# A change to a kernel

A Trainium2 kernel in raw Bass. Each change is traced through the code before it is run; then its result is given, and at the end why.

## The inputs

From the reference program:

~~~python
D_MODEL = 1024
BATCH = 1
SEQ = 1024
DEPTH = 1
CHUNK = 64
EPS = 1e-6
SSD_HEADS = 16
SSD_HEAD_DIM = 64
SSD_INNER = SSD_HEADS * SSD_HEAD_DIM
SSD_GROUPS = 4
SSD_HPG = SSD_HEADS // SSD_GROUPS
SSD_STATE = 128
SSD_CONV = 4
SSD_CONV_CH = SSD_INNER + 2 * SSD_GROUPS * SSD_STATE
HG_HEADS = 8
HG_KDIM = 128
HG_VDIM = 128
HG_K = HG_HEADS * HG_KDIM
HG_V = HG_HEADS * HG_VDIM
MIX_WIDTH = SSD_INNER + HG_V
IN_SIZES = (SSD_INNER, SSD_CONV_CH, SSD_HEADS, HG_K, HG_K, HG_V, HG_V)
IN_COLS = SSD_INNER + SSD_CONV_CH + SSD_HEADS + 2 * HG_K + 2 * HG_V
PEER_HEADS = 8
PEER_KEYS = 128
PEER_EXPERTS = PEER_KEYS * PEER_KEYS
PEER_TOPK = 16
PEER_QDIM = 256
PEER_HALF = PEER_QDIM // 2
PEER_BLOCK = 128
kernel_name = "hymba_ssd_hgrn2_peer_block"
_drawn_inputs = setup_inputs
def setup_inputs(seed: int = 0) -> dict:
    key = jax.random.key(seed)
    ks = jax.random.split(key, 20)
    f32 = jnp.float32
    nrm = lambda k, shape, sc: jax.random.normal(k, shape, f32) * sc
    dt0 = jnp.exp(jax.random.uniform(ks[4], (DEPTH, SSD_HEADS), f32, np.log(1e-3), np.log(1e-1)))
    return {
        "x": nrm(ks[0], (BATCH, SEQ, D_MODEL), 1.0),
        "ln_mix_w": 1.0 + nrm(ks[1], (DEPTH, D_MODEL), 0.05),
        "w_in": nrm(ks[2], (DEPTH, D_MODEL, IN_COLS), D_MODEL ** -0.5),
        "conv_w": nrm(ks[3], (DEPTH, SSD_CONV, SSD_CONV_CH), SSD_CONV ** -0.5),
        "conv_b": nrm(ks[5], (DEPTH, SSD_CONV_CH), 0.02),
        "dt_bias": dt0 + jnp.log(-jnp.expm1(-dt0)),
        "a_log": jnp.log(jax.random.uniform(ks[6], (DEPTH, SSD_HEADS), f32, 1.0, 16.0)),
        "d_skip": 1.0 + nrm(ks[7], (DEPTH, SSD_HEADS), 0.1),
        "ssd_norm_w": 1.0 + nrm(ks[8], (DEPTH, SSD_INNER), 0.05),
        "lb_logits": 1.0 + nrm(ks[9], (DEPTH + 1, HG_K), 0.1),
        "hg_norm_w": 1.0 + nrm(ks[10], (DEPTH, HG_V), 0.05),
        "w_out": nrm(ks[11], (DEPTH, MIX_WIDTH, D_MODEL), MIX_WIDTH ** -0.5),
        "ln_ffn_w": 1.0 + nrm(ks[12], (DEPTH, D_MODEL), 0.05),
        "w_query": nrm(ks[13], (DEPTH, D_MODEL, PEER_HEADS * PEER_QDIM), D_MODEL ** -0.5),
        "sub_keys": nrm(ks[14], (DEPTH, PEER_HEADS, 2, PEER_KEYS, PEER_HALF), PEER_HALF ** -0.5),
        "u_table": nrm(ks[15], (DEPTH, PEER_EXPERTS, D_MODEL), D_MODEL ** -0.5),
        "v_table": nrm(ks[16], (DEPTH, PEER_EXPERTS, D_MODEL), 0.5),
        "ln_final_w": 1.0 + nrm(ks[17], (D_MODEL,), 0.05),
    }
def setup_inputs(seed=0):
    import zlib
    import numpy as np
    out = dict(_drawn_inputs(seed))
    spreads = {}
    factors = {'lb_logits': 4.035}
    for name, (base, spread) in spreads.items():
        noise = np.random.default_rng([zlib.crc32(name.encode()), seed]).standard_normal(out[name].shape)
        drawn = base * np.exp(spread * noise) if base else spread * noise
        out[name] = __import__('jax').numpy.asarray(drawn.astype(out[name].dtype))
    for name, factor in factors.items():
        out[name] = (out[name] * factor).astype(out[name].dtype)
    return out
~~~

## The kernel

This version passes the check below. Parts that the changes do not touch are left out, as marked.

~~~python
from contextlib import ExitStack
import concourse.bass as bass
from concourse import mybir
ALU = mybir.AluOpType
ACT = mybir.ActivationFunctionType
AX = mybir.AxisListType
F32 = mybir.dt.float32
U32 = mybir.dt.uint32
P = 128
SEQ, D = 1024, 1024
NB = SEQ // P
KT = D // P
EPS = 1e-6
HALF, HC = SEQ // 2, NB // 2
GROUPS, HPG, HD = 4, 4, 64
XW = HPG * HD
# ... lines 17 to 31 left out
PH, TOPK, KEYS = 8, 16, 128
# ... lines 33 to 35 left out
DB = NB // 2
DU, GU = PH * DB, PH * (NB - DB)
UNITS = DU + GU
DS, STEPS = DU // 2, UNITS // 2
GE = 8
NG = KEYS // GE
SLOTS = 2 * GE
PAIRS = GU * TOPK // 2
ROWS = GU * TOPK
UNIT = TOPK // 2
# ... lines 46 to 51 stand in the diff
class Own:
    def __init__(self, eng, sem, per=0):
        self.eng, self.sem, self.per, self.base, self.n = eng, sem, per, 0, 0
    def at(self, i):
        self.base, self.n = i * self.per, 0
    def done(self, ins):
        self.step(ins)
        self.wait()
    def step(self, ins):
        ins.then_inc(self.sem, 1)
# ... lines 62 to 110 left out
def input_norm(nc, x, ln_w, w_ssd, C, hnT, w_group, group_in):
    with ExitStack() as ctx:
        def sb(name, shape, dt=F32):
            return ctx.enter_context(nc.sbuf_tensor("nrm_" + name, shape, dt))
        primed, spent = [], []
        def plain_sem(name):
            spent.append(ctx.enter_context(nc.semaphore("nrm_" + name)))
            return spent[-1]
        def sem(name):
            primed.append(plain_sem(name))
            return primed[-1]
# ... lines 122 to 126 left out
        BANKS = 4
        ps = ctx.enter_context(nc.psum_tensor("nrm_ps", [P, BANKS, 512], F32))
# ... lines 129 to 135 left out
        block = ctx.enter_context(nc.Block())
        @block.sync
        def _(sp):
            for b in range(NB):
                sp.dma_start(xs[:, b, :], xd[:, b, :]).then_inc(x_in[b], 16)
                if b == 0:
                    prime(sp, primed)
                    sp.dma_start(lnw[:], ln_w).then_inc(w_in, 16)
            for i, part in enumerate(SSD_PARTS):
                sp.dma_start(w_group[:, :, part], w_ssd[0, :, :, part]).then_inc(group_in[i], 16)
        @block.gpsimd
        def _(pool):
            constants(nc, pool, C, filled, cut, ident_ready)
        @block.scalar
        def _(act):
            for half in range(2):
                for b in range(HC * half, HC * (half + 1)):
                    act.wait_ge(x_in[b], 16)
                    if b >= 1:
                        act.wait_ge(squared, past(b))
                    nc.scalar.activation(sq[:], xs[:, b, :], ACT.Square, accum_out=ss[:, b:b + 1]).then_inc(squared, 1)
                hb = slice(HC * half, HC * (half + 1))
                act.wait_ge(meaned, past(half + 1))
                nc.scalar.activation(rs[:, hb], ss[:, hb], ACT.Sqrt).then_inc(rooted, 1)
            act.wait_ge(w_in, 16)
            for n in range(2 * KT):
                act.wait_ge(turned, past(n + 1))
                half, k = n // KT, n % KT
                nc.scalar.activation(hnT[:, half, k, :], ps[:, n % BANKS, :], ACT.Copy,
                                     scale=lnw[:, k:k + 1]).then_inc(stored, 1)
        @block.vector
        def _(dve):
            for half in range(2):
                hb = slice(HC * half, HC * (half + 1))
                dve.wait_ge(squared, past(HC * (half + 1)))
                nc.vector.tensor_scalar(ss[:, hb], ss[:, hb], 1.0 / D, EPS, ALU.mult, ALU.add).then_inc(meaned, 1)
                dve.wait_ge(rooted, past(half + 1))
                nc.vector.reciprocal(rs[:, hb], rs[:, hb]).then_inc(inverse, 1)
                dve.wait_ge(inverse, past(half + 1))
                for b in range(HC * half, HC * (half + 1)):
                    nc.vector.tensor_scalar(xs[:, b, :], xs[:, b, :], rs[:, b:b + 1], None, ALU.mult).then_inc(scaled, 1)
        @block.tensor
        def _(pe):
            pe.wait_ge(ident_ready, 1)
            for n in range(2 * KT):
                half, k = n // KT, n % KT
                pe.wait_ge(scaled, past(HC * (half + 1)))
                if n >= BANKS:
                    pe.wait_ge(stored, past(n - BANKS + 1))
                for j in range(HC):
                    mm = nc.tensor.transpose(ps[:, n % BANKS, j * P:(j + 1) * P],
                                             xs[:, HC * half + j, k * P:(k + 1) * P], C["ident"][:])
                mm.then_inc(turned, 1)
# ... lines 189 to 195 left out
def ssd(nc, w, w_in, w_ssd, par, w_hg, C, hnT, Y, spent):
    with ExitStack() as ctx:
        def sb(name, shape, dt=F32):
            return ctx.enter_context(nc.sbuf_tensor("ssd_" + name, shape, dt))
        primed = []
        def plain_sem(name):
            return ctx.enter_context(nc.semaphore("ssd_" + name))
        def sem(name):
            primed.append(plain_sem(name))
            return primed[-1]
# ... lines 206 to 251 left out
        block = ctx.enter_context(nc.Block())
# ... lines 253 to 257 left out
        def _(sp):
            prime(sp, primed)
            sp.dma_start(pr[:], par).then_inc(par_in, 16)
            for s in spent:
                sp.sem_clear(s)
            for kt in range(KT):
                sp.dma_start(first_weights(Y, kt), w_hg[0, :, kt, :]).then_inc(head_in, 16)
            with sp.Fori(1, GROUPS) as u:
                for i, part in enumerate(SSD_PARTS):
                    sp.wait_ge(piece_made, past(u * 2 * SSD_PIECES - (SSD_PIECES - 2 * i - 1 if i < CT else 0)))
                    sp.dma_start(w[:, :, part], w_ssd[bass.ds(u, 1), :, :, part].rearrange("o p k c -> p (o k) c")
                                 ).then_inc(w_in[i], 16)
        @block.gpsimd
        def _(pool):
            nc.gpsimd.memset(raw[:, 0, :, 0:PAD], 0.0).then_inc(padded, 1)
            with pool.Fori(0, GROUPS) as u:
                for c in range(NB):
                    if c % HC == 0:
                        pool.wait_ge(dt_ready, past(u * 2 + c // HC + 1))
                    pool.wait_ge(stage_a, past(u * NB + c))
                    nc.gpsimd.tensor_tensor(awide[:], a[:, c, :].unsqueeze(2).to_broadcast([P, HPG, P]),
                                            C["ones"][:].unsqueeze(1).to_broadcast([P, HPG, P]),
                                            ALU.mult).then_inc(wide_ready, 1)
# ... lines 281 to 328 left out
                        nc.tensor.transpose(ps_turn[:, i * P:(i + 1) * P], xc[:, i, cols(c)], C["ident"][:])
# ... lines 330 to 422 left out
        def _(dve):
# ... lines 424 to 481 left out
            def body(u, last):
                pu = pr[:, bass.ds(u, 1), :].rearrange("p o c -> p (o c)")
                for c in range(NB):
# ... lines 485 to 513 left out
                    ins = nc.vector.tensor_tensor(state[:], state[:],
# ... lines 515 to 520 left out
                    own.done(nc.vector.tensor_tensor(y[:], y[:], skip[:], ALU.add))
                    own.done(nc.vector.tensor_tensor(
                        Y[:, c, bass.ds(u * XW, XW)], y[:].rearrange("p r d -> p (r d)"), zs[:, c, :], ALU.mult))
                    dve.sem_inc(chunk_done, 1)
                    if c % HC == HC - 1:
                        own.check()
            dve.wait_ge(a_logged, past(1))
# ... lines 528 to 534 stand in the diff
        primed = []
        def plain_sem(name):
            return ctx.enter_context(nc.semaphore("hg_" + name))
        def sem(name):
            primed.append(plain_sem(name))
            return primed[-1]
        def psum(name, shape):
            return ctx.enter_context(nc.psum_tensor("hg_" + name, shape, F32))
# ... lines 543 to 559 left out
        ss = sb("ss", [P, NB])
        masked = sb("masked", [P, LEVELS + 1, P])
# ... lines 562 to 567 stand in the diff
        ps_o = psum("ps_o", [P, 512])
        ps_state = psum("ps_state", [P, 512])
        w_in, lb_in = [plain_sem(f"w_in{i}") for i in range(len(HG_PARTS))], plain_sem("lb_in")
# ... lines 571 to 575 left out
        span, decayed, weighted = sem("span"), sem("decayed"), sem("weighted")
        stage_a, stage_b, mask_done = sem("stage_a"), sem("stage_b"), sem("mask_done")
# ... lines 578 to 583 stand in the diff
            with eng.Fori(0, HEADS - 1) as u:
                body(u, False)
            body(HEADS - 1, True)
        @block.sync
        def _(sp):
            prime(sp, primed)
            sp.dma_start(lbl[:], lb_logits).then_inc(lb_in, 16)
            for i, part in enumerate(HG_PARTS):
                sp.dma_start(w[:, :, part], w_hg[1, :, :, part]).then_inc(w_in[i], 16)
            with sp.Fori(2, HEADS) as u:
                for i, part in enumerate(HG_PARTS):
# ... lines 595 to 600 stand in the diff
                if half == 0 and p <= 2:
# ... lines 602 to 605 left out
                for kt in range(KT):
                    if p < 2:
                        mm = nc.tensor.matmul(bank, w[:, kt, p * P:(p + 1) * P],
                                              hnT[:, half, kt, :],
                                              start=(kt == 0), stop=(kt == KT - 1))
                    else:
                        mm = nc.tensor.matmul(bank[:, 0:2 * P], hnT[:, half, kt, cols(p - 2)],
                                              w[:, kt, 2 * P:4 * P], start=(kt == 0), stop=(kt == KT - 1))
                mm.then_inc(piece_made, 1)
# ... lines 615 to 627 left out
                    nc.tensor.transpose(ps_turn[:, 0:P], ke[:, cols(c)], C["ident"][:]).then_inc(stage_a, 1)
# ... lines 629 to 642 left out
        def _(act):
# ... lines 644 to 676 left out
            def body(u, last):
                for c in range(NB):
# ... lines 679 to 681 left out
                    nc.scalar.activation(ken[:], ps_turn[:, 0:P], ACT.Copy).then_inc(ken_ready, 1)
# ... lines 683 to 687 left out
                    if last and half == 1:
                        for b in (2 * (c % HC), 2 * (c % HC) + 1):
                            act.wait_ge(y_squared, past(b))
                            nc.scalar.activation(raw_f[:], Y[:, b, 0:D], ACT.Square,
                                                 accum_out=ysq[:, b:b + 1]).then_inc(y_squared, 1)
                    act.wait_ge(o_gated, past(u * NB + c + 1))
                    if c == 0:
                        act.wait_ge(kept, past(u))
# ... lines 696 to 701 stand in the diff
            nc.scalar.activation(lb[:], lb[:], ACT.Sigmoid).then_inc(lb_ready, 1)
            act.wait_ge(lb_ready, past(1))
            nc.scalar.activation(oml[:], lb[:], ACT.Copy, scale=-1.0, bias=1.0).then_inc(lb_ready, 1)
# ... lines 705 to 711 left out
        def _(dve):
# ... lines 713 to 801 left out
def need(eng, sem, count):
    if count > 0:
        eng.wait_ge(sem, count)
class Route:
    def __init__(self, nc, ctx):
        def sb(name, shape, dt=F32):
            return ctx.enter_context(nc.sbuf_tensor("route_" + name, shape, dt))
        def sem(name):
            return ctx.enter_context(nc.semaphore("route_" + name))
# ... lines 811 to 822 left out
        self.count = sb("count", [P, KEYS])
        self.hit = sb("hit", [P, TOPK, NCAND])
        self.neg = sb("neg", [P, 1])
        self.gx = sb("gx", [P, TOPK])
        self.gsum = sb("gsum", [P, 1])
        flat = self.ut[:].rearrange("p s k c -> p (s k c)")
        self.picks = [flat[:, i * DB * P:(i + 1) * DB * P] for i in range(4)]
        self.wk_in = [sem("wk_in0"), sem("wk_in1")]
        self.q_made, self.q_out, self.scores_made, self.scores_out, self.picked = (
# ... lines 832 to 837 stand in the diff
def unit_head(n):
    return n // 2 % PH
def route_keys(nc, dve, own, R, n):
# ... lines 841 to 853 left out
    for p in range(2):
        ins = nc.vector.max_index(R.ix[:, p, 8:16], top[:, p, 8:16], R.sc2[:, p, :])
# ... lines 856 to 858 left out
def route_pairs(nc, dve, own, R, n):
    at = 0
# ... lines 861 to 863 left out
        to = R.ce[:, :, at:at + r * m]
# ... lines 865 to 872 left out
        ins = nc.vector.tensor_tensor(to, rows, keys, ALU.add)
# ... lines 874 to 883 left out
def route_experts(nc, dve, own, R, n, chosen):
    own.now(nc.vector.tensor_tensor(R.hit[:], R.count[:, 0:NCAND].unsqueeze(1).to_broadcast([P, TOPK, NCAND]),
                                    R.placef[:].unsqueeze(2).to_broadcast([P, TOPK, NCAND]), ALU.is_equal))
    own.now(nc.vector.tensor_tensor(R.hit[:], R.hit[:], R.ce[:, 1, :].unsqueeze(1).to_broadcast([P, TOPK, NCAND]),
                                    ALU.mult))
    return nc.vector.tensor_reduce(chosen, R.hit[:], AX.X, ALU.add)
def route_gates(nc, dve, own, R, n, gate):
    dve.wait_ge(R.gates_ready, n + 1)
    own.now(nc.vector.reciprocal(R.gsum[:], R.gsum[:]))
    nc.vector.tensor_scalar(gate, R.gx[:], R.gsum[:], None, ALU.mult).then_inc(R.gated, 1)
class OwnAll:
    def __init__(self, eng, sem):
        self.eng, self.sem, self.n = eng, sem, 0
    def step(self, ins):
        ins.then_inc(self.sem, 1)
        self.n += 1
    def hold(self):
        self.eng.wait_ge(self.sem, self.n)
# ... lines 902 to 908 stand in the diff
        primed = []
        def plain_sem(name):
            return ctx.enter_context(nc.semaphore("mo_" + name))
        def sem(name):
            primed.append(plain_sem(name))
            return primed[-1]
        def psum(name, shape):
            return ctx.enter_context(nc.psum_tensor("mo_" + name, shape, F32))
# ... lines 917 to 919 left out
        yT = sb("yT", [P, MT, P])
# ... lines 921 to 926 stand in the diff
        ps_x = psum("ps_x", [P, 4, P])
        ps_q = psum("ps_q", [P, 2, 2, 2 * P])
        ps_s = psum("ps_s", [P, 2, 2, KEYS])
# ... lines 930 to 932 left out
        HEADS_IN = [[], [], [0, 1, 2], [3, 4, 5], [6, 7, 8], [9, 10, 11], [12, 13, 14], [15]]
# ... lines 934 to 936 left out
        w_in, s_in, x_in = [plain_sem(f"w_in{g}") for g in range(NG)], plain_sem("s_in"), plain_sem("x_in")
# ... lines 938 to 943 left out
        counted, counts_ready = plain_sem("counted"), plain_sem("counts_ready")
        x_turned, x_out, dve_own = plain_sem("x_turned"), plain_sem("x_out"), plain_sem("dve_own")
        xd = x.rearrange("o (b p) d -> p (o b) d", p=P)
        block = ctx.enter_context(nc.Block())
# ... lines 948 to 950 left out
        def _(sp):
            prime(sp, primed)
            sp.dma_start(mw[:], mix_w).then_inc(s_in, 16)
            sp.dma_start(fw[:], ffn_w).then_inc(s_in, 16)
            for g in range(NG):
                ks = slice(g * GRP, (g + 1) * GRP)
                sp.dma_start(w[:, ks, :], w_out[:, ks, :]).then_inc(w_in[g], 16)
            for i in range(2):
                sp.dma_start(wk_of[i], w_route[i]).then_inc(R.wk_in[i], 16)
            for b in range(NB):
                sp.wait_ge(h_ready, past(b))
                sp.dma_start(xr, xd[:, b, :]).then_inc(x_in, 16)
                for i in HEADS_IN[b - 1] if b else []:
                    if i + 2 < DS:
                        sp.wait_ge(R.scores_made, i + 1)
                        sp.dma_start(wk_of[i % 2], w_route[(i + 2) % PH]).then_inc(R.wk_in[i % 2], 16)
        @block.tensor
        def _(pe):
# ... lines 969 to 976 left out
                        mm = nc.tensor.transpose(bank[:, j, :], Y[:, b, k * P:(k + 1) * P], C["ident"][:])
# ... lines 978 to 984 left out
                    mm = nc.tensor.transpose(ps_x[:, j, :], Y[:, b, D + k * P:D + (k + 1) * P], C["ident"][:])
# ... lines 986 to 995 left out
            def query(i):
                pe.wait_ge(R.wk_in[i % 2], 16 * (i // 2 + 1))
                need(pe, R.q_out, i - 1)
                pe.wait_ge(x_out, 4 * (i // PH + 1))
                wq = wk_of[i % 2][:, 0:KT * 2 * P].rearrange("p (k c) -> p k c", k=KT)
                for p in range(2):
                    for k in range(KT):
                        mm = nc.tensor.matmul(ps_q[:, i % 2, p, :], wq[:, k, p * P:(p + 1) * P],
                                              xnT[:, 0, k, i // PH * 2 * P:(i // PH + 1) * 2 * P],
                                              start=(k == 0), stop=(k == KT - 1))
                mm.then_inc(R.q_made, 1)
            def score(i):
# ... lines 1008 to 1010 left out
                for j in range(2):
                    for p in range(2):
                        mm = nc.tensor.matmul(ps_s[:, j, p, :], R.qs[:, p, cols(j)], keys[:, p, :],
# ... lines 1014 to 1016 left out
            for b in range(NB):
                now, late = HEADS_IN[b], late_head(b - 1)
# ... lines 1019 to 1026 left out
                if 1 <= b <= DB:
                    turn_x(b - 1, 1)
                if now:
                    query(now[0])
# ... lines 1031 to 1041 stand in the diff
        def _(act):
            act.wait_ge(s_in, 32)
# ... lines 1044 to 1051 left out
            def x_copy(b, part):
                act.wait_ge(x_turned, 2 * b + part + 1)
                nc.scalar.activation(xnT[:, 0, part * 4:(part + 1) * 4, cols(b)], ps_x[:], ACT.Copy).then_inc(x_out, 1)
# ... lines 1055 to 1104 left out
                    gates(2 * now[1])
# ... lines 1106 to 1117 stand in the diff
            def scale_y(b):
                nc.vector.tensor_scalar(Y[:, b, 0:D], Y[:, b, 0:D], ysq[:, b:b + 1], None, ALU.mult
                                        ).then_inc(ys_scaled, 1)
            def pick_place(n):
                at = unit_block(n) * P + unit_head(n) * TOPK
                return slice(at, at + TOPK)
            def gate_of(n):
                route_gates(nc, dve, own, R, n, R.picks[D_GATE][:, pick_place(n)])
            def route(n):
                route_keys(nc, dve, own, R, n)
# ... lines 1128 to 1134 stand in the diff
            nc.vector.reciprocal(osq[:], osq[:]).then_inc(inverse, 1)
            nc.vector.reciprocal(ysq[:], ysq[:]).then_inc(inverse, 1)
            dve.wait_ge(inverse, past(2))
            scale_y(0)
# ... lines 1139 to 1144 stand in the diff
                dve.wait_ge(product, past(b + 1))
                nc.vector.tensor_tensor(Y[:, b, 0:D], ps_h[:].rearrange("p a c -> p (a c)"), xr,
                                        ALU.add).then_inc(h_ready, 1)
# ... lines 1148 to 1152 left out
                nc.vector.tensor_scalar(ss[:, b:b + 1], ss[:, b:b + 1], 1.0 / D, EPS, ALU.mult,
                                        ALU.add).then_inc(h_meaned, 1)
# ... lines 1155 to 1165 left out
def peer(nc, w_route, u_cols, u_rows, v_rows, fin_w, sel, C, Y, hnT, R, out):
    with ExitStack() as ctx:
        def sb(name, shape, dt=F32):
            return ctx.enter_context(nc.sbuf_tensor("peer_" + name, shape, dt))
        def sem(name):
            return ctx.enter_context(nc.semaphore("peer_" + name))
        def psum(name, shape):
            return ctx.enter_context(nc.psum_tensor("peer_" + name, shape, F32))
# ... lines 1174 to 1176 left out
        mt = sb("mt", [P, 2, SEQ])
# ... lines 1178 to 1184 stand in the diff
        dots = sb("dots", [P, 8])
# ... lines 1186 to 1190 left out
        ps_s = psum("ps_s", [P, 2, 2, KEYS])
        ps_t = psum("ps_t", [P, 4, P])
# ... lines 1193 to 1196 left out
        ut, wk, qs, picks = R.ut, R.wk, R.qs, R.picks
        mflat = mt[:].rearrange("p s c -> p (s c)")
        hot_a = [mflat[:, i * 512:(i + 1) * 512].rearrange("p (q c) -> p q c", q=4) for i in range(2)]
        hot_b = [mflat[:, 1024 + i * 512:1024 + (i + 1) * 512].rearrange("p (q c) -> p q c", q=4) for i in range(2)]
# ... lines 1201 to 1206 left out
        def ht(e, tb=None):
            s = e % GE
            cut = slice(0, 512) if tb is None else cols(tb)
            return Y[:, s // 2, D + s % 2 * 512:D + (s % 2 + 1) * 512][:, cut]
# ... lines 1211 to 1214 left out
        def m_tile(e):
# ... lines 1216 to 1223 stand in the diff
                            [sem(f"v_in{i}") for i in range(2)])
# ... lines 1225 to 1230 left out
        written, dve_own = sem("written"), sem("dve_own")
# ... lines 1232 to 1242 stand in the diff
        def weights_in(i):
            return 16 * (DS // 2 + i - DS + 1)
        def last_slot(b):
            return ((b - DB) // 2 + 1) * 2 * PH * UNIT
        def finish_order(f):
            return DB + f if f < NB - DB else f - (NB - DB)
        FINISH_IN_LOOP = 2
        @block.sync
        def _(sp):
            sp.dma_start(wk[:], w_route[0]).then_inc(R.wk_in[1], 16)
            sp.dma_start(fw[:], fin_w).then_inc(fw_in, 16)
            sp.wait_ge(R.scores_made, DS + 1)
            sp.dma_start(wk[:], w_route[1]).then_inc(R.wk_in[1], 16)
# ... lines 1256 to 1264 stand in the diff
                sp.wait_ge(sel_out[i], sel_stores(i))
            for g in range(NG):
                need(sp, o_made, g * GE)
                sp.dma_start(va[:], vd[:, g * GE:g * GE + GE // 2, :]).then_inc(v_in[0], 16)
                sp.dma_start(vb, vd[:, g * GE + GE // 2:(g + 1) * GE, :]).then_inc(v_in[1], 16)
                for e in range(g * GE + 2, min((g + 1) * GE + 2, KEYS)):
                    sp.wait_ge(s_made, e - 1)
                    sp.dma_start(ut[:, e % 2], u_cols[e]).then_inc(u_in[e % 2], 16)
# ... lines 1273 to 1284 stand in the diff
                pool.indirect_dma_start(ur[:, r % RING, :], None, u_rows,
                                        bass.IndirectOffsetOnAxis(ap=index[:, r // TOPK % 4, r % TOPK:r % TOPK + 1], axis=0)
                                        ).then_inc(got_u[r % RING], 16)
            def v_row(r):
                pool.wait_ge(R.routed, DU + r // TOPK + 1)
                need(pool, comb_done, r - RING + 1)
# ... lines 1291 to 1306 left out
        def _(pe):
            def query(i):
                pe.wait_ge(R.wk_in[1], weights_in(i))
                need(pe, R.q_out, i)
                pe.wait_ge(x_out, 4 * ((i - DS) // PH + 1))
                for p in range(2):
                    for k in range(KT):
                        mm = nc.tensor.matmul(ps_q[:, p, :], wq[:, k, p * P:(p + 1) * P], xg[:, k, :],
                                              start=(k == 0), stop=(k == KT - 1))
                mm.then_inc(R.q_made, 1)
            def score(i):
                pe.wait_ge(R.q_out, i + 1)
                need(pe, R.scores_out, i)
                for j in range(2):
                    for p in range(2):
                        mm = nc.tensor.matmul(ps_s[:, j, p, :], qs[:, p, cols(j)], wkeys[:, p, :],
                                              start=True, stop=True)
                mm.then_inc(R.scores_made, 1)
            def turn_x(r):
# ... lines 1326 to 1332 stand in the diff
                mm.then_inc(x_turned, 1)
            def turn_picks(b):
                pe.wait_ge(split_done, 1)
# ... lines 1336 to 1350 stand in the diff
                    score(DS)
                pe.wait_ge(hot_a_ready, j + 1)
                pe.wait_ge(hot_b_ready, j + 1)
                need(pe, staged, 2 * (j - 1))
                for q in range(4):
                    mm = nc.tensor.matmul(ps_o[:, j % 2, q * P:(q + 1) * P], hot_a[j % 2][:, q, :], hot_b[j % 2][:, q, :],
                                          start=True, stop=True)
                mm.then_inc(sel_made, 1)
            pe.wait_ge(staged, 2 * M_GROUPS)
            for slot in range(PAIRS):
# ... lines 1361 to 1377 left out
                else:
# ... lines 1379 to 1384 left out
                    for j in range(GE):
# ... lines 1386 to 1388 left out
                        mm = nc.tensor.matmul(ps_o[:, o % OB, :], ht(e, tb), v_tile(e, half),
# ... lines 1390 to 1392 left out
        def _(act):
            def query_out(i):
                act.wait_ge(R.q_made, i + 1)
                act.wait_ge(R.scores_made, i)
                nc.scalar.activation(qs[:], ps_q[:], ACT.Copy).then_inc(R.q_out, 1)
            def score_out(i):
                act.wait_ge(R.scores_made, i + 1)
                act.wait_ge(R.picked, 2 * i)
                nc.scalar.activation(R.sc[:], ps_s[:], ACT.Copy).then_inc(R.scores_out, 1)
# ... lines 1402 to 1405 left out
            def x_copy(r):
# ... lines 1407 to 1409 left out
                nc.scalar.activation(xg[:, r % 2 * 4:(r % 2 + 1) * 4, cols(r // 2 % 2)], ps_t[:],
# ... lines 1411 to 1418 stand in the diff
                if j % PER_BATCH == 0:
                    need(act, sel_out[x % 4], 16 * (x // 4))
                if hh == 0:
                    act.wait_ge(sel_made, j + 1)
                source = ps_o[:, j % 2, :].rearrange("p (q i) -> p q i", q=4)[:, :, hh * 64:(hh + 1) * 64]
                to = stage[x % 4]
                if x % 4 == 2:
                    nc.scalar.activation(to.rearrange("p b (i t) -> p b i t", t=SELB)[:, :, :, t:t + 4],
                                         source.rearrange("p q (b i) -> p b i q", b=4), ACT.Copy).then_inc(staged, 1)
                else:
                    nc.scalar.activation(to.rearrange("p b (i t) -> p (b i) t", t=SELB)[:, :, t:t + 4],
                                         source.rearrange("p q i -> p i q"), ACT.Copy).then_inc(staged, 1)
# ... lines 1431 to 1454 left out
            def square(f):
# ... lines 1456 to 1459 left out
                else:
                    act.wait_ge(comb_done, 2 * PH * TOPK * ((b - DB) // 2 + 1))
# ... lines 1462 to 1466 left out
            def store(f):
                b = finish_order(f)
                act.wait_ge(f_normed, f + 1)
                act.dma_start(od[:, b, :], Y[:, b, D:MIX]).then_inc(written, 16)
            for r in range(4):
                x_copy(r)
# ... lines 1473 to 1480 stand in the diff
                    score_out(DS)
                place_out(j, 0)
                place_out(j, 1)
                if j in ROUTE_AT:
                    gates(DU + ROUTE_AT.index(j))
            load_sel(0)
            load_sel(1)
            for slot in range(PAIRS):
# ... lines 1489 to 1507 left out
                for f in range(FINISH_IN_LOOP):
                    at = last_slot(finish_order(f))
# ... lines 1510 to 1522 left out
        def _(dve):
            own = OwnAll(dve, dve_own)
            def experts(n):
                own.now(route_experts(nc, dve, own, R, n, chosen[:]))
                nc.vector.tensor_copy(index[:, (n - DU) % 4, :], chosen[:]).then_inc(R.routed, 1)
                route_gates(nc, dve, own, R, n, gate[:, (n - DU) % 4, :])
            def hot(j):
                b = j // (P // 4)
# ... lines 1531 to 1540 stand in the diff
                    e = g * GE + s
                    dve.wait_ge(gelu_done, e + 1)
                    if e % 2 == 0:
                        dve.wait_ge(m_in[e // 2 % 2], 16 * (e // 4 + 1))
                    h = ht(e).rearrange("p (q t) -> p q t", t=SELB)
                    nc.vector.tensor_tensor(h, h, m_tile(e), ALU.mult).then_inc(h_made, 1)
                else:
# ... lines 1548 to 1552 left out
                    nc.vector.tensor_tensor(hb, hb, ps_o[:, o % OB, :], ALU.add).then_inc(o_added, 1)
# ... lines 1554 to 1560 left out
            def combine(r):
# ... lines 1562 to 1567 left out
                nc.vector.scalar_tensor_tensor(out=hb, in0=vr[:, s, :], scalar=hid[:, c:c + 1], in1=hb,
                                               op0=ALU.mult, op1=ALU.add).then_inc(comb_done, 1)
            def mean(f):
                dve.wait_ge(f_squared, f + 1)
                nc.vector.tensor_scalar(fss[:, f:f + 1], fss[:, f:f + 1], 1.0 / D, EPS, ALU.mult,
                                        ALU.add).then_inc(f_meaned, 1)
# ... lines 1574 to 1576 left out
            def norm(f):
                b = finish_order(f)
                if f == 0:
                    dve.wait_ge(fw_in, 16)
# ... lines 1581 to 1590 stand in the diff
                    n = DU + ROUTE_AT.index(j)
                    route_keys(nc, dve, own, R, n)
                    route_pairs(nc, dve, own, R, n)
                    experts(n)
            for slot in range(PAIRS + 1):
# ... lines 1596 to 1610 left out
                for f in range(FINISH_IN_LOOP):
                    at = last_slot(finish_order(f))
# ... lines 1613 to 1622 left out
def block_program(nc, x, ln_w, w_ssd, par, w_hg, lb_logits, w_out, mix_w, ffn_w, w_route, u_cols, u_rows, v_rows,
                  fin_w, sel, out):
    with ExitStack() as ctx:
        C = {n: ctx.enter_context(nc.sbuf_tensor(n, [P, P], F32)) for n in ("ident", "ones", "tri", "below")}
        hnT = ctx.enter_context(nc.sbuf_tensor("hnT", [P, 2, KT, HALF], F32))
# ... lines 1628 to 1642 stand in the diff
    def first(name):
# ... lines 1644 to 1658 left out
    w_hg = [np.concatenate([w[:, :, at_q + j * D + h * P:at_q + j * D + (h + 1) * P] for j in range(4)], 2)
# ... lines 1660 to 1686 left out
    sel = nc.dram_tensor("sel", [SEQ // 2 // SELB, KEYS, KEYS, SELB], F32).ap()
    block_program(nc, sel=sel, out=out, **args)
    r = run_bass_kernel_spmd(nc, [{"in_" + n: a for n, a in arrays.items()}], core_ids=[0])
    return r.results[0]["out_0"]
~~~

## The check

Each version is built for the chip and then run in the instruction-level simulator with its race detector on. The run must end, and the outputs must be finite and agree with the reference within bounds. A version can fail by a data race, a semaphore race, a deadlock, NaN or inf, wrong values, a read of memory that it has not written, or a refusal by the build. The simulator fills memory that was never written with NaN and refuses most reads of bytes that still belong to an earlier tile.

## Change 1, to the kernel above

~~~diff
--- before.py
+++ after.py
@@ -46,6 +46,8 @@
 RING = 5
 OB = 3
 SELB = 64
+SU = DU // 2
+MB = DB // 2
 LOW = -3.0e38
 def cols(c):
     return slice(c * P, (c + 1) * P)
@@ -528,7 +530,7 @@
             for part in range(4):
                 prepare(0, 0, part)
             groups(dve, body)
-def hgrn(nc, w_hg, lb_logits, C, hnT, Y, osq, ysq):
+def hgrn(nc, w_hg, lb_logits, C, hnT, Y, osq, ysq, sel, sel_zeroed):
     with ExitStack() as ctx:
         def sb(name, shape, dt=F32):
             return ctx.enter_context(nc.sbuf_tensor("hg_" + name, shape, dt))
@@ -562,6 +564,7 @@
         att = sb("att", [P, P])
         ken = sb("ken", [P, P])
         state = sb("state", [P, P])
+        zero = sb("zero", [P, 512])
         ps_piece = psum("ps_piece", [P, 2, 512])
         ps_att = psum("ps_att", [P, LEVELS + 1, P])
         ps_turn = psum("ps_turn", [P, 512])
@@ -578,6 +581,7 @@
         ken_ready, att_ready, state_ready = sem("ken_ready"), sem("att_ready"), sem("state_ready")
         o_squared, o_gated, kept = sem("o_squared"), sem("o_gated"), sem("kept")
         own_prep, cleared, y_squared = sem("own_prep"), sem("cleared"), sem("y_squared")
+        zero_ready = plain_sem("zero_ready")
         block = ctx.enter_context(nc.Block())
         EARLY = 4
         def heads(eng, body):
@@ -595,6 +599,10 @@
                     sp.wait_ge(piece_made, past(u * 2 * HG_PIECES - (HG_PIECES - i - 1 if i < 2 else 0)))
                     sp.dma_start(w[:, :, part], w_hg[bass.ds(u, 1), :, :, part].rearrange("o p k c -> p (o k) c")
                                  ).then_inc(w_in[i], 16)
+        @block.gpsimd
+        def _(pool):
+            nc.gpsimd.memset(zero[:], 0.0).then_inc(zero_ready, 1)
+            pool.wait_ge(sel_zeroed, 16 * 2 * MB)
         @block.tensor
         def _(pe):
             def piece(u, half, p):
@@ -696,6 +704,10 @@
                     act.wait_ge(o_squared, past(u * NB + c))
                     nc.scalar.activation(junk[:], ps_o[:, 0:P], ACT.Square,
                                          accum_out=ss[:, c:c + 1]).then_inc(o_squared, 1)
+            act.wait_ge(zero_ready, 1)
+            for batch in range(2 * MB):
+                act.dma_start(sel[batch].rearrange("a i t -> a (i t)").rearrange("a (r c) -> a r c", c=512),
+                              zero[:].unsqueeze(1).to_broadcast([P, KEYS * SELB // 512, 512])).then_inc(sel_zeroed, 16)
             for p in range(HG_PIECES):
                 first_out(0, p)
             act.wait_ge(lb_diff, past(1))
@@ -832,6 +844,7 @@
             sem("q_made"), sem("q_out"), sem("scores_made"), sem("scores_out"), sem("picked"))
         self.best_ready, self.gates_ready, self.routed, self.gated = (
             sem("best_ready"), sem("gates_ready"), sem("routed"), sem("gated"))
+        self.scattered = [sem("scattered0"), sem("scattered1")]
 D_CHOSEN, D_GATE, D_FIRST, D_SECOND = range(4)
 def unit_block(n):
     return n // (2 * PH) * 2 + n % 2
@@ -902,7 +915,7 @@
     def now(self, ins):
         self.step(ins)
         self.hold()
-def mix_out(nc, x, w_out, mix_w, ffn_w, w_route, C, Y, osq, ysq, xnT, R):
+def mix_out(nc, x, w_out, mix_w, ffn_w, w_route, sel, sel_zeroed, C, Y, osq, ysq, xnT, R):
     with ExitStack() as ctx:
         def sb(name, shape, dt=F32):
             return ctx.enter_context(nc.sbuf_tensor("mo_" + name, shape, dt))
@@ -921,6 +934,10 @@
         ss = sb("ss", [P, NB])
         rs = sb("rs", [P, NB])
         count_u = sb("count_u", [P, KEYS], U32)
+        base_u = sb("base_u", [P, MB], U32)
+        base = sb("base", [P, MB])
+        chosen = sb("chosen", [P, TOPK])
+        sel_index = sb("sel_index", [P, SU, TOPK], U32)
         ps_y = psum("ps_y", [P, 4, P])
         ps_y2 = psum("ps_y2", [P, 4, P])
         ps_h = psum("ps_h", [P, 2, 512])
@@ -1031,11 +1048,10 @@
                 multiply(b, LATE).then_inc(product, 1)
                 if b + 1 < NB:
                     turn_y(b + 1, LATE)
-                if len(now) == 3:
-                    query(now[1])
                 if now:
                     score(now[0])
                 if len(now) == 3:
+                    query(now[1])
                     query(now[2])
                     score(now[1])
         @block.scalar
@@ -1106,12 +1122,27 @@
             gates(DU - 1)
         @block.gpsimd
         def _(pool):
-            nc.gpsimd.iota(count_u[:], pattern=[[1, KEYS]], base=0, channel_multiplier=0).then_inc(counted, 1)
+            nc.gpsimd.iota(count_u[:], pattern=[[1, KEYS]], base=0, channel_multiplier=0)
+            nc.gpsimd.iota(base_u[:], pattern=[[0, MB]], base=0, channel_multiplier=1).then_inc(counted, 1)
             pool.wait_ge(inverse, past(2))
             for b in range(NB):
                 hb = Y[:, b, D:MIX].rearrange("p (h d) -> p h d", h=HEADS)
                 nc.gpsimd.tensor_tensor(hb, hb, osq[:, b, :].unsqueeze(2).to_broadcast([P, HEADS, P]),
                                         ALU.mult).then_inc(ys_copied, 1)
+            pool.wait_ge(sel_zeroed, 16 * 2 * MB)
+            for n in range(SU):
+                pool.wait_ge(R.routed, n + 1)
+                pool.wait_ge(R.gated, n + 1)
+                if n >= 2:
+                    pool.wait_ge(R.scattered[n % 2], 16 * TOPK * (n // 2))
+                for k in range(TOPK):
+                    at = unit_block(n) * P + unit_head(n) * TOPK + k
+                    pool.indirect_dma_start(sel.rearrange("q a i (t o) -> (q a i t) o", o=1),
+                                            bass.IndirectOffsetOnAxis(ap=sel_index[:, n, k:k + 1], axis=0),
+                                            R.picks[D_GATE][:, at:at + 1], None,
+                                            compute_op=ALU.add).then_inc(R.scattered[n % 2], 16)
+            for i in range(2):
+                pool.wait_ge(R.scattered[i], 16 * TOPK * (SU // 2))
         @block.vector
         def _(dve):
             own = OwnAll(dve, dve_own)
@@ -1128,7 +1159,13 @@
                 if n > 0:
                     gate_of(n - 1)
                 route_pairs(nc, dve, own, R, n)
-                route_experts(nc, dve, own, R, n, R.picks[D_CHOSEN][:, pick_place(n)]).then_inc(R.routed, 1)
+                if n < SU:
+                    own.now(route_experts(nc, dve, own, R, n, chosen[:]))
+                    b = unit_block(n)
+                    nc.vector.tensor_scalar(sel_index[:, n, :], chosen[:], float(SELB), base[:, b:b + 1],
+                                            ALU.mult, ALU.add).then_inc(R.routed, 1)
+                else:
+                    route_experts(nc, dve, own, R, n, R.picks[D_CHOSEN][:, pick_place(n)]).then_inc(R.routed, 1)
             nc.vector.tensor_scalar(osq[:], osq[:], 1.0 / P, EPS, ALU.mult, ALU.add).then_inc(meaned, 1)
             nc.vector.tensor_scalar(ysq[:], ysq[:], 1.0 / D, EPS, ALU.mult, ALU.add).then_inc(meaned, 1)
             dve.wait_ge(rooted, past(2))
@@ -1139,6 +1176,10 @@
             scale_y(1)
             dve.wait_ge(counted, 1)
             own.now(nc.vector.tensor_copy(R.count[:], count_u[:]))
+            own.now(nc.vector.tensor_copy(base[:], base_u[:]))
+            own.now(nc.vector.tensor_scalar(base[SELB:P, :], base[SELB:P, :], float(KEYS * KEYS * SELB - SELB), None,
+                                            ALU.add))
+            own.now(nc.vector.tensor_scalar(base[:, 1:2], base[:, 1:2], float(2 * KEYS * KEYS * SELB), None, ALU.add))
             for b in range(NB):
                 now = HEADS_IN[b]
                 dve.wait_ge(x_in, (b + 1) * 16)
@@ -1178,7 +1219,7 @@
         xg = sb("xg", [P, KT, 2 * P])
         fw = sb("fw", [P, D])
         chosen = sb("chosen", [P, TOPK])
-        first_key = sb("first_key", [P, DB * P], U32)
+        first_key = sb("first_key", [P, MB * P], U32)
         pickedT = sb("pickedT", [P, 2, 3, P])
         index = sb("index", [P, 4, TOPK], U32)
         gate = sb("gate", [P, 4, TOPK])
@@ -1216,8 +1257,7 @@
             return mt[:, e // 2 % 2, :].rearrange("p (q two t) -> p q two t", two=2, t=SELB)[:, :, e % 2, :]
         fw_in = sem("fw_in")
         split_done, pick_turned, pick_out = sem("split_done"), sem("pick_turned"), sem("pick_out")
-        hot_a_ready, hot_b_found, hot_b_ready, sel_made, staged = (
-            sem("hot_a_ready"), sem("hot_b_found"), sem("hot_b_ready"), sem("sel_made"), sem("staged"))
+        hot_a_ready, hot_b_ready, sel_made, staged = sem("hot_a_ready"), sem("hot_b_ready"), sem("sel_made"), sem("staged")
         sel_out = [sem(f"sel_out{i}") for i in range(4)]
         x_turned, x_out = sem("x_turned"), sem("x_out")
         u_in, m_in, v_in = ([sem(f"u_in{i}") for i in range(2)], [sem(f"m_in{i}") for i in range(2)],
@@ -1232,11 +1272,10 @@
         od = out.rearrange("o (b p) d -> p (o b) d", p=P)
         vd = v_rows.rearrange("(a e) d -> a e d", e=KEYS)
         block = ctx.enter_context(nc.Block())
-        M_GROUPS = DB * P // 4
+        M_GROUPS = MB * P // 4
         PER_BATCH = SELB // 4
-        HALVES = 2 * DB * P // SELB
-        LATE_PICKS = {40: 2, 72: 3}
-        QUERY_AT, ROUTE_AT = 4, (24, 72)
+        HALVES = 2 * MB * P // SELB
+        QUERY_AT, ROUTE_AT = 4, (16, 40)
         END = PAIRS
         def sel_stores(i):
             return 16 * ((HALVES - 1 - i) // 4 + 1)
@@ -1256,9 +1295,9 @@
             for x in range(HALVES):
                 batch, hh = x // 2, x % 2
                 sp.wait_ge(staged, 2 * (PER_BATCH * (batch + 1) - 1) + hh + 1)
-                to = sel[batch, :, hh * 64:(hh + 1) * 64, :]
+                to = sel[2 * MB + batch, :, hh * 64:(hh + 1) * 64, :]
                 sp.dma_start(to.rearrange("a (g i) t -> a g (i t)", g=4), stage[x % 4]).then_inc(sel_out[x % 4], 16)
-            sp.wait_ge(pick_turned, DB)
+            sp.wait_ge(pick_turned, MB)
             for e in range(2):
                 sp.dma_start(ut[:, e % 2], u_cols[e]).then_inc(u_in[e % 2], 16)
             for i in range(2):
@@ -1273,12 +1312,6 @@
             sp.wait_ge(written, NB * 16)
         @block.gpsimd
         def _(pool):
-            for j in range(M_GROUPS):
-                b, t = j // (P // 4), j % (P // 4) * 4
-                pool.wait_ge(hot_b_found, j + 1)
-                nc.gpsimd.tensor_tensor(hot_b[j % 2], hot_b[j % 2],
-                                        pickedT[:, b % 2, 2, t:t + 4].unsqueeze(2).to_broadcast([P, 4, KEYS]),
-                                        ALU.mult).then_inc(hot_b_ready, 1)
             def u_row(r):
                 pool.wait_ge(R.routed, DU + r // TOPK + 1)
                 need(pool, dot_done, r - RING + 1)
@@ -1326,7 +1359,7 @@
                 b, part = DB + r // 2, r % 2
                 need(pe, x_out, r)
                 if r > 3:
-                    pe.wait_ge(pick_out, DB)
+                    pe.wait_ge(pick_out, MB)
                 for j in range(4):
                     k = part * 4 + j
                     mm = nc.tensor.transpose(ps_t[:, j, :], Y[:, b, D + k * P:D + (k + 1) * P], C["ident"][:])
@@ -1336,15 +1369,13 @@
                 pe.wait_ge(x_out, 4)
                 need(pe, pick_out, b)
                 for i, part in enumerate((D_FIRST, D_SECOND, D_GATE)):
-                    mm = nc.tensor.transpose(ps_t[:, i, :], picks[part][:, cols(b)], C["ident"][:])
+                    mm = nc.tensor.transpose(ps_t[:, i, :], picks[part][:, cols(DB - MB + b)], C["ident"][:])
                 mm.then_inc(pick_turned, 1)
             for r in range(4):
                 turn_x(r)
             turn_picks(0)
             turn_picks(1)
             for j in range(M_GROUPS):
-                if j in LATE_PICKS:
-                    turn_picks(LATE_PICKS[j])
                 if j == QUERY_AT:
                     query(DS)
                 if j == QUERY_AT + 2:
@@ -1411,8 +1442,7 @@
                                      ACT.Copy).then_inc(x_out, 1)
             def pick_copy(b):
                 act.wait_ge(pick_turned, b + 1)
-                need(act, sel_made, (b - 1) * (P // 4))
-                nc.scalar.activation(pickedT[:, b % 2], ps_t[:, 0:3, :], ACT.Copy).then_inc(pick_out, 1)
+                nc.scalar.activation(pickedT[:, b], ps_t[:, 0:3, :], ACT.Copy).then_inc(pick_out, 1)
             def place_out(j, hh):
                 x = j // PER_BATCH * 2 + hh
                 t = j % PER_BATCH * 4
@@ -1473,8 +1503,6 @@
             pick_copy(0)
             pick_copy(1)
             for j in range(M_GROUPS):
-                if j in LATE_PICKS:
-                    pick_copy(LATE_PICKS[j])
                 if j == QUERY_AT:
                     query_out(DS)
                 if j == QUERY_AT + 2:
@@ -1531,10 +1559,13 @@
                 dve.wait_ge(pick_out, b + 1)
                 need(dve, sel_made, j - 1)
                 t = j % (P // 4) * 4
-                for hot, part, found in ((hot_b, 1, hot_b_found), (hot_a, 0, hot_a_ready)):
-                    nc.vector.tensor_tensor(hot[j % 2], R.count[:].unsqueeze(1).to_broadcast([P, 4, KEYS]),
-                                            pickedT[:, b % 2, part, t:t + 4].unsqueeze(2).to_broadcast([P, 4, KEYS]),
-                                            ALU.is_equal).then_inc(found, 1)
+                nc.vector.tensor_tensor(hot_a[j % 2], R.count[:].unsqueeze(1).to_broadcast([P, 4, KEYS]),
+                                        pickedT[:, b, 0, t:t + 4].unsqueeze(2).to_broadcast([P, 4, KEYS]),
+                                        ALU.is_equal).then_inc(hot_a_ready, 1)
+                for q in range(4):
+                    ins = nc.vector.tensor_scalar(hot_b[j % 2][:, q, :], R.count[:], pickedT[:, b, 1, t + q:t + q + 1],
+                                                  pickedT[:, b, 2, t + q:t + q + 1], ALU.is_equal, ALU.mult)
+                ins.then_inc(hot_b_ready, 1)
             def dense(q):
                 g, s = q // SLOTS, q % SLOTS
                 if s < GE:
@@ -1581,10 +1612,13 @@
                 dve.wait_ge(f_inverse, f + 1)
                 nc.vector.scalar_tensor_tensor(out=Y[:, b, D:MIX], in0=Y[:, b, 0:D], scalar=frs[:, f:f + 1], in1=fw[:],
                                                op0=ALU.mult, op1=ALU.mult).then_inc(f_normed, 1)
-            own.now(nc.vector.tensor_scalar(first_key[:], picks[D_CHOSEN], 1.0 / KEYS, 0.5 / KEYS - 0.5, ALU.mult, ALU.add))
-            own.now(nc.vector.tensor_copy(picks[D_FIRST], first_key[:]))
-            nc.vector.scalar_tensor_tensor(out=picks[D_SECOND], in0=picks[D_FIRST], scalar=-float(KEYS),
-                                           in1=picks[D_CHOSEN], op0=ALU.mult, op1=ALU.add).then_inc(split_done, 1)
+            late = slice((DB - MB) * P, DB * P)
+            own.now(nc.vector.tensor_scalar(first_key[:], picks[D_CHOSEN][:, late], 1.0 / KEYS, 0.5 / KEYS - 0.5,
+                                            ALU.mult, ALU.add))
+            own.now(nc.vector.tensor_copy(picks[D_FIRST][:, late], first_key[:]))
+            nc.vector.scalar_tensor_tensor(out=picks[D_SECOND][:, late], in0=picks[D_FIRST][:, late], scalar=-float(KEYS),
+                                           in1=picks[D_CHOSEN][:, late], op0=ALU.mult, op1=ALU.add
+                                           ).then_inc(split_done, 1)
             for j in range(M_GROUPS):
                 hot(j)
                 if j in ROUTE_AT:
@@ -1628,15 +1662,16 @@
         Y = ctx.enter_context(nc.sbuf_tensor("Y", [P, NB, MIX], F32))
         osq = ctx.enter_context(nc.sbuf_tensor("osq", [P, NB, HEADS], F32))
         ysq = ctx.enter_context(nc.sbuf_tensor("ysq", [P, NB], F32))
+        sel_zeroed = ctx.enter_context(nc.semaphore("sel_zeroed"))
         with nc.sbuf_tensor("reset", [P, SEQ], F32) as reset, nc.sbuf_tensor("lmask", [P, LEVELS + 1, P], F32) as lmask:
             C["reset"], C["lmask"] = reset, lmask
             with nc.sbuf_tensor("w_group", [P, KT, SSD_COLS], F32) as w_group, ExitStack() as sems:
                 group_in = [sems.enter_context(nc.semaphore(f"group_in{i}")) for i in range(len(SSD_PARTS))]
                 spent = input_norm(nc, x, ln_w, w_ssd, C, hnT, w_group, group_in)
                 ssd(nc, w_group, group_in, w_ssd, par, w_hg, C, hnT, Y, spent)
-            hgrn(nc, w_hg, lb_logits, C, hnT, Y, osq, ysq)
+            hgrn(nc, w_hg, lb_logits, C, hnT, Y, osq, ysq, sel, sel_zeroed)
         R = Route(nc, ctx)
-        mix_out(nc, x, w_out, mix_w, ffn_w, w_route, C, Y, osq, ysq, hnT, R)
+        mix_out(nc, x, w_out, mix_w, ffn_w, w_route, sel, sel_zeroed, C, Y, osq, ysq, hnT, R)
         peer(nc, w_route, u_cols, u_rows, v_rows, fin_w, sel, C, Y, hnT, R, out)
 def laid_out(inputs):
     import numpy as np
~~~

### Trace

1. The diff, in order.
- Constants: DB = 4 and DU = 32, so SU = 16 and MB = 2.
- hgrn: SBUF `zero` [P,512] (2 KiB per partition), semaphore `zero_ready`, a Pool memset, four ACT stores into DRAM `sel`, and `sel_zeroed`.
- Route: two `scattered` semaphores.
- mix_out: `base_u`, `base`, `chosen`, `sel_index`; `query(now[1])` moves; second iota; scatter loop on Pool; index arithmetic on DVE.
- peer: `first_key` halves; `hot_b_found` and the Pool multiply go; M_GROUPS = 64, HALVES = 8, ROUTE_AT = (16, 40); stores go to `sel[2 * MB + batch]`; `pickedT[:, b]`; LATE_PICKS goes; `hot_b` is made on DVE; the split covers only `late`.
- block_program: `sel_zeroed` allocated outside all stages.

2. Zeroing. `sel[batch]` is [128,128,64], flattened to [128,8192] and then [128,16,512]. The source is `zero` broadcast to [P, 8192 // 512 = 16, 512], so the shapes agree. Batches 0..3 are written, 4 x 16 = 64 on `sel_zeroed`. The memset precedes through `act.wait_ge(zero_ready, 1)`. Could `zero` be freed while a store reads it? hgrn's Pool ends with `pool.wait_ge(sel_zeroed, 16 * 2 * MB)` = 64, the full total, which the Trainium skill's page on DMA makes the proof that all data has landed. A repeated source is allowed there too. Per engine that is 128 x 16 / 16 = 128 runs of 2 KiB, far below 65,535. This closes.

3. Does the scatter find zeros? mix_out repeats the wait for 64, and nothing printed clears `sel_zeroed`. Closed.

4. Addresses. `sel` is [8,128,128,64]. The wanted element is ((batch*128 + first)*128 + second)*64 + t, and `chosen` is first*128 + second, as the `late` split confirms. The index is `chosen*64 + base`. base starts as p (`channel_multiplier=1`, step 0 over MB columns). Partitions 64..127 get + 1,048,576 - 64, which gives batch 1 with t = p - 64. Column 1 gets + 2,097,152, so batches 2 and 3. Largest: 16383*64 + 127 + 1,048,512 + 2,097,152 = 4,194,303, the last element of batch 3 and below 2^24, so fp32 is exact. Units n = 0..15 give unit_block 0 or 1, inside base's two columns. Closed.

5. Who writes the index inputs? `base_u` is written by the second iota, which carries `counted`; `count_u` by the first, now without an increment. Could DVE read `count_u` early? Each Q7 core finishes its share of an instruction before starting the next, the GpSimd queue is strict FIFO, and the second instruction completes only when all eight cores report. The second completion therefore follows the first on each core. The iotas write different tensors. `base` is copied and adjusted under `own.now` each time, the slice starting at partition 64, before the unit loop. Closed, relying on per-core order.

6. Unit order. For n < SU, `own.now(route_experts(..., chosen[:]))` completes before `tensor_scalar` reads `chosen`; that instruction raises `R.routed` once, as the other branch does. Each unit has its own `sel_index[:, n, :]`, so no slot is reused. The next write to `chosen` comes behind many held instructions of the next unit. Counts reach 32 as before. Closed.

7. Scatter. Unit n waits for routed n+1 and gated n+1. Gate n is produced by `gate_of(n)` inside route(n+1); for n = 15 that is route(16), which exists. DVE waits on nothing in Pool's scatter loop, so there is no cycle. Trips: n = 0 and 1 skip the parity wait; n = 2 waits for scattered[0] >= 256; n = 8 for 1024; n = 15 for scattered[1] >= 1792; the end for 2048 on both. At each wait the sum issued on that semaphore equals the value awaited, so early completions of a later DMA cannot fill it.

8. Two accumulates on one element? The DMA page warns that an accumulate beside another access of the same bytes loses additions, and that a repeated index within one DMA does too. Within one DMA the 128 partitions are 128 tokens, so indices differ. Across the sixteen k of a unit, one token and one head, the picks are distinct key pairs. Across heads an expert may repeat for a token: n and n+2 share a block, and the parity wait orders them. n and n+1 are different blocks, hence different batches. The bytes are disjoint. A detector taking an indirect destination as all of `sel` would still object to the sixteen unordered DMAs; nothing printed shows which footprint it uses. This stays open as a risk.

9. Operands. Accumulate is SWDGE only, and Pool issues it. Source [P,1] fp32 and destination fp32 in DRAM involve no cast. The [8388608, 1] view indexed on axis 0 mirrors the gather from `u_rows`. The Trainium skill does not say how the builder treats so long an axis.

10. Source lifetime. `R.picks[D_GATE]` lies in `R.ut`, which peer later loads. Pool's final waits for 2048 end all reads in mix_out's block. They also place the scatters before peer's reads of `sel`. Closed.

11. Moved query. PE was query(1), score(0), query(2), score(1); it is now score(0), query(1), query(2), score(1). Could score(0) now wait on something needing query(1)? `R.qs` is one buffer, read by score(0), so query_out(1) already had to follow score(0); ACT's work for score(0) cannot lie behind it. query(1) reads `wk_of[1]`, reloaded only after scores_made 2. The full ACT order is left out, but this dependence decides it. Closed.

12. Split and picks. `late` is columns 256..511, blocks 2 and 3, units 16..31, which still write D_CHOSEN. `first_key` has 256 columns. `turn_picks(b)` reads cols(2+b), the same columns. D_FIRST and D_SECOND outside `late` are never written, and no printed line reads them. PE's second turn waits for pick_out 1; SP waits for pick_turned 2 and turn_x for pick_out 2, the new total. `pickedT[:, b]` has one slot per b, so dropping ACT's `sel_made` wait loses nothing.

13. hot. j = 0..63 gives b = 0..1. `hot_b` row q is (count == second) * gate through two fp32 [P,1] scalars, legal by the VectorE page, which requires equal dtypes. Four instructions, the increment on the last; the DVE queue is strict FIFO, so the last completes behind the other three. PE waits for j+1 on both semaphores. Overwriting slot j%2 waits for sel_made j-1, which covers group j-2. The removed Pool block's `hot_b_found` has no other printed waiter. Closed.

14. Staging. x runs 0..7: j = 63 gives x = 6 and 7. Each stage slot is stored twice and sel_stores(i) = 32 for every i. Destinations are batches 4..7, which complete the eight batches with the zeroed 0..3. ROUTE_AT 16 comes after score_out at j = 6. ACT's gates at 16 follow place_out(16), whose `hot(16)` precedes DVE's route. 40 works alike. PE's wait for staged 128 is 2*64. Closed.

15. Space and semaphores. hgrn grows 2 KiB, and mix_out by 8 + 8 + 64 + 1024 = 1104 bytes; totals cannot be formed from the printed lines. Four semaphores are added and one removed; their totals rest on left-out lines.

16. Weighing. No certain fault was found. The riskiest new access is the accumulating scatter into `sel`, closed by `pool.wait_ge(R.scattered[n % 2], 16 * TOPK * (n // 2))` and the distinctness of picks within a unit. The remaining risk is a detector with a coarse view of indirect writes, then a build refusal of that operand. The forecast is a pass.

Verdict before the run: it passes the check (chance of passing: 69 in 100).

### Result

The version passed the check. It also gave the right result on a Trainium2 chip.

## Why change 1 passed

A near version failed with a data race:

~~~text
RaceCondition: Single-core race (core 0)
WRITE(mo_count_u) without proper synchronization with prior op READ(hg_zero) that updates sel_zeroed to 64, but this WRITE only waited on sel_zeroed >= 0. The prior op is SDMA packets on HWDGE queue of Activation (qActDynamicHW) engines 0,1,2,3,4,5,6,7,8,9,10,11,12,13,14,15 (#3 on engine 0).
Prior Instruction I-3548 : ACT DMACopy out=[dt.float32@sel_set+3145728:[[512, 2048], [1, 1], [1, 512]]] in=[dt.float32@hg_zero_set:[[512, 128], [0, 16], [1, 512]]] queue=qActDynamicHW mode=Copy oob_is_err=True cce_op=AluOpType.bypass single_packet=False ant_dge_precooked=False  update:S[sel_zeroed]+=16
[cut]
~~~

From that version to this one:

~~~diff
--- before.py
+++ after.py
@@ -603,4 +603,5 @@
         def _(pool):
             nc.gpsimd.memset(zero[:], 0.0).then_inc(zero_ready, 1)
+            pool.wait_ge(sel_zeroed, 16 * 2 * MB)
         @block.tensor
         def _(pe):
~~~

The easiest place to break was the lifetime of hgrn's `zero`. Four ACT stores, `act.dma_start(sel[batch]...)`, may still be reading it after they are issued, and `zero` is freed when hgrn's stack closes. mix_out then allocates its own tensors, and its Pool queue at once runs `nc.gpsimd.iota(count_u[:], ...)`.

The line that keeps this right is `pool.wait_ge(sel_zeroed, 16 * 2 * MB)` in hgrn's Pool block. It asks for 64, the full total of the four stores, and by the Trainium skill's page on DMA only the full count means that all the data has landed.

The near version lacks exactly that line. Its message names the pair: the write of `mo_count_u` against the read of `hg_zero` by the store at offset 3145728, which is 3 x 1048576, so batch 3, the last. That store raises `sel_zeroed` to 64 while the write "only waited on sel_zeroed >= 0". mix_out has the same wait, but it stands before the scatter loop, after both iotas, so it could not protect `count_u`.

The scatter itself is ordered by that second wait and by the `R.scattered` waits at the exact totals; what those leave unordered touches different elements, since units n and n+1 use different batches and the picks within a unit are distinct.

The trace in hindsight. Step 2 decided it: it asked whether `zero` could be freed under a store and closed that with hgrn's wait for 64, the line that the near version lacks. Step 16 ranked the scatter as the riskiest access instead. The result settles step 8's doubt about the sixteen unordered accumulates of one unit, as far as this checker goes, and step 9's about the long index axis; the chip run also gave right values. It settles step 15's space and semaphore totals, which rested on left-out lines. Step 11 also leaned on an ACT order that is not printed.

To carry over. When a DMA reads a scratch buffer that is freed at the end of a stage, check that the stage itself waits for the DMA's full completion count, since a later stage's wait may stand after the first write to the reused bytes.
